# A change to a kernel

A Trainium2 kernel in Tile for eight cores. Each change is traced through the code before it is run; then its result is given, and at the end why.

## The inputs

From the reference program:

~~~python
D_MODEL = 1024
BATCH = 1
SEQ = 512
DEPTH = 1
EPS = 1e-6
POOL_WINDOWS = (2, 4, 8, 16)
POOL_GROUPS = 4
POOL_WIDTH = D_MODEL // 2
POOL_GROUP_DIM = POOL_WIDTH // POOL_GROUPS
DN_HEADS = 8
DN_HEAD_DIM = 128
DN_WIDTH = DN_HEADS * DN_HEAD_DIM
CONV_WIDTH = 4
CHUNK = 64
PEER_HEADS = 8
N_KEYS = 128
N_EXPERTS = N_KEYS * N_KEYS
PEER_TOPK = 16
PEER_HALF = 128
PEER_QUERY_DIM = 2 * PEER_HALF
PEER_BLOCK = 64
SPLIT_POINTS = (
    POOL_WIDTH,
    POOL_WIDTH + 3 * DN_WIDTH,
    POOL_WIDTH + 4 * DN_WIDTH,
    POOL_WIDTH + 4 * DN_WIDTH + DN_HEADS,
    POOL_WIDTH + 4 * DN_WIDTH + 2 * DN_HEADS,
    POOL_WIDTH + 4 * DN_WIDTH + 2 * DN_HEADS + D_MODEL,
)
IN_COLS = POOL_WIDTH + 4 * DN_WIDTH + 2 * DN_HEADS + 2 * D_MODEL
kernel_name = "hybrid_pool_deltanet_peer_block"
_drawn_inputs = setup_float32
def setup_float32(seed: int = 0) -> dict:
    key = jax.random.key(0)
    ks = jax.random.split(key, 20)
    f32 = jnp.float32
    def nrm(k, shape, scale):
        return scale * jax.random.normal(k, shape, f32)
    def gain(k, shape):
        return 1.0 + 0.05 * jax.random.normal(k, shape, f32)
    dt = jnp.exp(jax.random.uniform(ks[7], (DEPTH, DN_HEADS), f32, math.log(1e-3), math.log(1e-1)))
    dt_bias = dt + jnp.log(-jnp.expm1(-dt))
    a_log = jnp.log(jax.random.uniform(ks[8], (DEPTH, DN_HEADS), f32, 1.0, 16.0))
    return {
        "x": jax.random.normal(ks[0], (BATCH, SEQ, D_MODEL), f32),
        "mix_norm_w": gain(ks[1], (DEPTH, D_MODEL)),
        "w_in": nrm(ks[2], (DEPTH, D_MODEL, IN_COLS), D_MODEL ** -0.5),
        "pool_w": nrm(ks[3], (DEPTH, POOL_GROUPS, POOL_GROUP_DIM, POOL_GROUP_DIM), POOL_GROUP_DIM ** -0.5),
        "pool_scale": 1.0 + 0.1 * jax.random.normal(ks[4], (DEPTH, POOL_WIDTH), f32),
        "conv_w": nrm(ks[5], (DEPTH, CONV_WIDTH, 3 * DN_WIDTH), CONV_WIDTH ** -0.5),
        "a_log": a_log,
        "dt_bias": dt_bias,
        "dn_norm_w": gain(ks[6], (DEPTH, DN_HEAD_DIM)),
        "w_pool_up": nrm(ks[9], (DEPTH, POOL_WIDTH, D_MODEL), POOL_WIDTH ** -0.5),
        "w_dn_up": nrm(ks[10], (DEPTH, DN_WIDTH, D_MODEL), DN_WIDTH ** -0.5),
        "w_mix_out": nrm(ks[11], (DEPTH, D_MODEL, D_MODEL), D_MODEL ** -0.5),
        "ffn_norm_w": gain(ks[12], (DEPTH, D_MODEL)),
        "peer_w_query": nrm(ks[13], (DEPTH, D_MODEL, PEER_HEADS * PEER_QUERY_DIM), D_MODEL ** -0.5),
        "peer_keys_1": nrm(ks[14], (DEPTH, PEER_HEADS, N_KEYS, PEER_HALF), PEER_HALF ** -0.5),
        "peer_keys_2": nrm(ks[15], (DEPTH, PEER_HEADS, N_KEYS, PEER_HALF), PEER_HALF ** -0.5),
        "peer_down": nrm(ks[16], (DEPTH, N_EXPERTS, D_MODEL), D_MODEL ** -0.5),
        "peer_up": nrm(ks[17], (DEPTH, N_EXPERTS, D_MODEL), PEER_HEADS ** -0.5),
        "final_norm_w": gain(ks[18], (D_MODEL,)),
    }
def setup_float32(seed=0):
    import zlib
    import numpy as np
    out = dict(_drawn_inputs(seed))
    spreads = {}
    factors = {}
    for name, (base, spread) in spreads.items():
        noise = np.random.default_rng([zlib.crc32(name.encode()), seed]).standard_normal(out[name].shape)
        drawn = base * np.exp(spread * noise) if base else spread * noise
        out[name] = __import__('jax').numpy.asarray(drawn.astype(out[name].dtype))
    for name, factor in factors.items():
        out[name] = (out[name] * factor).astype(out[name].dtype)
    return out
def setup_inputs():
    return {k: jnp.asarray(v).astype(jnp.bfloat16) for k, v in setup_float32(0).items()}
~~~

## The kernel

This version passes the check below. Parts that the changes do not touch are left out, as marked.

~~~python
from collections import deque
import ml_dtypes
import numpy as np
import concourse.bass as bass
import concourse.tile as tile
from concourse import mybir
from concourse.kernels.custom_comms.mesh import tile_mesh_einops_device
F32 = mybir.dt.float32
BF = mybir.dt.bfloat16
U32 = mybir.dt.uint32
ALU = mybir.AluOpType
ACT = mybir.ActivationFunctionType
AX = mybir.AxisListType
ET = mybir.EngineType
NC = 8
GROUPS = [list(range(NC))]
T = 512
D = 1024
TO = T // NC
EPS = 1e-6
NEG = -3.0e38
RECTS = ((0, 1, 16), (1, 1, 8), (2, 2, 5), (4, 4, 3), (8, 8, 1))
NCAND = sum(n * m for _, n, m in RECTS)
LEVELS = (2, 4, 8, 16, 32, 64, 128)
def input_shard_spec():
    return {}
def const_tables():
    i = np.arange(128)
    def bd(b):
        return (i[:, None] // b == i[None, :] // b).astype(np.float32)
# ... lines 31 to 44 left out
    return (pt.astype(ml_dtypes.bfloat16), np.concatenate(cb, 1).astype(ml_dtypes.bfloat16),
            np.concatenate(cf, 1).astype(np.float32), sel.astype(ml_dtypes.bfloat16))
def kernel(tc: tile.TileContext, ins: dict, outs: list) -> None:
    with tc.manual_schedule(engines={ET.PE, ET.Activation, ET.DVE}):
        body(tc, ins, outs)
def body(tc, ins, outs):
# ... lines 51 to 53 left out
    V, S, G, PE = nc.vector, nc.scalar, nc.gpsimd, nc.tensor
# ... lines 55 to 62 left out
    with tc.tile_pool(name="cst", bufs=1) as cst, \
         tc.tile_pool(name="ps", bufs=5, space=bass.MemoryType.PSUM) as psp, \
         tc.tile_pool(name="ps2", bufs=3, space=bass.MemoryType.PSUM) as psq:
        def pst(shape=(128, 512), dt=F32):
            return psp.tile(list(shape), dt, name="ps", tag="ps")
        s2 = tc.tile_pool(name="s2", bufs=1, side="right")
        s2p = s2.__enter__()
        e1_cm = tc.tile_pool(name="e1", bufs=1, side="right")
        e1 = e1_cm.__enter__()
        sw = tc.tile_pool(name="sw", bufs=1, side="right")
        swp = sw.__enter__()
        ep_cm = tc.tile_pool(name="ep", bufs=1)
        ep = ep_cm.__enter__()
        ident = cst.tile([128, 128], BF, name="ident")
        ones_b = cst.tile([128, 512], BF, name="ones_b")
        ones_m = ones_b[:, 0:128]
        V.memset(ones_b[:], 1.0)
        rows = e1.tile([8, 128], BF, name="rows")
        rowc = e1.tile([12, 128], BF, name="rowc")
        rows2 = e1.tile([21, 128], BF, name="rows2")
        x_sb = e1.tile([128, 4, D], BF, name="x_sb", tag="x_sb")
        wh = {key: e1.tile([128, 8, n], BF, name="wh", tag=f"wh{key}")
              for key, n in (("K", 128), ("V", 128), ("Q", 128), ("Z", 128), ("0", 128), ("1", 128), ("P", 66))}
        adt = ep.tile([128, 2], BF, name="adt")
        S.dma_start(out=rows[:], in_=ins["mix_norm_w"][0].rearrange("(k p) -> k p", p=128))
# ... lines 88 to 90 left out
        with tc.manual_schedule(engines={ET.Pool}):
# ... lines 92 to 96 left out
            Pz = ep.tile([128, 7, 4, 64], F32, name="Pz")
        S.preload_act_table_set("natural_log_exp_and_others")
        HB = 512
        def ldw(key, c, o=0, n=128):
            nc.sync.dma_start(out=wh[key][:, :, o:o + n], in_=w_in[:, :, bass.ds(c, n)])
        ldw("P", pid * 64, 0, 64)
# ... lines 103 to 105 left out
        cf = ep.tile([128, 2, 128], F32, name="cf")
# ... lines 107 to 111 left out
        mk = ep.tile([128, 7, 128], BF, name="mk")
# ... lines 113 to 117 left out
        ptab = ep.tile([128, 3, 128], BF, name="ptab")
# ... lines 119 to 123 left out
        downT = cst.tile([128, 8, 16, 128], BF, name="downT")
        hT = cst.tile([128, 8, TO], F32, name="hT")
        x2 = cst.tile([128, 8, 8, TO], BF, name="x2")
        xn2 = cst.tile([128, 8, TO], BF, name="xn2")
        eps_t = cst.tile([128, 1], F32, name="eps_t")
        epq = cst.tile([128, 1], F32, name="epq")
        e16 = cst.tile([128, 1], F32, name="e16")
        wq = cst.tile([128, 8, 256], BF, name="wq")
        keysT = cst.tile([128, 2, 128], BF, name="keysT")
        sel = cst.tile([128, TO], BF, name="sel")
# ... lines 134 to 136 left out
        TT = [ep.tile([128, 384], BF, name=f"TT{n}") for n in range(4)]
        Tm = [t_[:, 0:128] for t_ in TT]
        Tt = [t_[:, 128:256] for t_ in TT]
        dnup = swp.tile([128, 8, D], BF, name="dnup")
        plup = swp.tile([128, 4, D], BF, name="plup")
        plw = swp.tile([64, 8, 128], BF, name="plw")
        mixw = swp.tile([128, 8, D], BF, name="mixw")
        xo = s2p.tile([TO, D], BF, name="xo")
        kst = s2p.tile([128, 2, 128], BF, name="kst")
        dn_d = ins["peer_down"][0].rearrange("(a b) d -> a b d", b=128)
        dsts = {}
        def load_dn(q4, ap):
            nc.sync.dma_start(out=ap, in_=dn_d[:, bass.ds(pid * 16 + q4, 1), :].rearrange("a b d -> a (b d)"))
            dsts[q4] = ap
        def load_early():
            nc.sync.dma_start(out=dnup[:], in_=ins["w_dn_up"][0].rearrange("(k p) n -> p k n", p=128))
            nc.sync.dma_start(out=mixw[:], in_=ins["w_mix_out"][0].rearrange("(k p) n -> p k n", p=128))
            xa = e1.tile([128, 4, D], BF, name="xa", tag="x_sb")
            for q4 in range(4):
                load_dn(q4, xa[:, q4, :])
            nc.sync.dma_start(out=wq[:], in_=ins["peer_w_query"][0].rearrange("(k p) n -> p k n", p=128)[:, :, bass.ds(pid * 256, 256)])
        def load_wh(keys):
            for key in keys:
                t_ = e1.tile([128, 8, 128], BF, name="xw", tag=f"wh{key}")
                V.memset(t_[0:1, 0, 0:2], 0.0)
                load_dn(4 + "KQVZ01".index(key), t_[:].rearrange("p k c -> p (k c)"))
# ... lines 163 to 169 left out
        nxt_unit = [0]
        def bg(n, engs="VA", pool="q", lag=1):
            for u in range(n):
                if nxt_unit[0] >= 32:
                    break
                q4, hh = divmod(nxt_unit[0], 2)
                dst = dsts[q4]
                if pool == "q":
                    p = psq.tile([128, 4, 128], BF, name="psd", tag="psd")
                else:
                    p = pst([128, 4, 128], BF)
                for k in range(4):
                    kk = 4 * hh + k
                    PE.transpose(p[:, k, :], dst[:, kk * 128:(kk + 1) * 128], ident[:])
                def evac(e, p=p, q4=q4, hh=hh):
                    (V.tensor_copy if e == "V" else S.copy)(downT[:, 4 * hh:4 * hh + 4, q4, :], p[:])
                pend.append((evac, engs[nxt_unit[0] % len(engs)]))
                nxt_unit[0] += 1
                while len(pend) > lag:
                    f, e = pend.popleft()
                    f(e)
        def bg_flush():
            while pend:
                f, e = pend.popleft()
                f(e)
        def warm(n, pool="q"):
            for _ in range(n):
                p = pst() if pool == "p" else psq.tile([128, 512], F32, name="psd", tag="psd")
                PE.matmul(p[:], ones_m, ones_b[:], start=True, stop=True)
        vecs = e1.tile([128, 8], F32, name="vecs")
        vecc = e1.tile([128, 12], F32, name="vecc")
        vec2 = cst.tile([128, 21], F32, name="vec2")
        ss1 = e1.tile([128, 4], F32, name="ss1")
        rs1 = e1.tile([128, 4], F32, name="rs1")
        mh = ep.tile([128, 4], F32, name="mh")
        V.memset(mh[:], -0.5)
        xT = ep.tile([128, 8, T], BF, name="xT")
        pre = ep.tile([128, 3, T + 4], BF, name="pre")
        V.memset(pre[:, :, 0:4], 0.0)
        bin1 = ep.tile([128, 8, 3, TO], BF, name="bin1")
        bout1 = s2p.tile([128, 8, 3, TO], BF, name="bout1")
        V.memset(bin1[64:128, :, 2, :], 0.0)
        def ssq(i, a):
            junk = ep.tile([128, D], BF, name="junk", tag="scr", bufs=2)
            if a:
                act(junk[:], x_sb[:, i, :], ACT.Square, accum_out=ss1[:, i:i + 1])
            else:
                V.scalar_tensor_tensor(junk[:], x_sb[:, i, :], 1.0, x_sb[:, i, :], ALU.mult, ALU.mult,
                                       accum_out=ss1[:, i:i + 1])
        xb = {}
        def xtr(i):
            half, i2 = divmod(i, 2)
            for kk in range(2):
                if i2 == 0:
                    xb[half, kk] = pst([128, 4, 256], BF)
                for k in range(4):
                    PE.transpose(xb[half, kk][:, k, i2 * 128:(i2 + 1) * 128],
                                 x_sb[:, i, (4 * kk + k) * 128:(4 * kk + k + 1) * 128], ident[:])
        def xevac(half, engs="VAVAVAVA", o=0):
            for e, kx in zip(engs, (0, 4, 1, 5, 2, 6, 3, 7)[o:]):
                dst = xT[:, kx, half * 256:(half + 1) * 256]
                src = xb[half, kx // 4][:, kx % 4, :]
                if e == "V":
                    V.tensor_scalar(dst, src, vecs[:, kx:kx + 1], None, ALU.mult)
                else:
                    act(dst, src, ACT.Copy, scale=vecs[:, kx:kx + 1])
        def rows_t(src, n, dst):
            p = psq.tile([128, n], BF, name="psd", tag="psd")
            PE.transpose(p[:], src[:], ident[:n, :n])
            V.tensor_copy(dst[:], p[:])
        def rs_of(i, n=1):
            act(rs1[:, i:i + n], ss1[:, i:i + n], ACT.Ln, scale=1.0 / D, bias=eps_t[:])
            act(rs1[:, i:i + n], rs1[:, i:i + n], ACT.Exp, scale=-0.5)
        def scale_x(i, eng):
            eng.tensor_scalar(x_sb[:, i, :], x_sb[:, i, :], rs1[:, i:i + 1], 0.0, ALU.mult, ALU.add)
# ... lines 245 to 267 left out
        diag = ep.tile([128, 12, 128], BF, name="diag")
        def build_diag(j, eng):
            eng.tensor_tensor(diag[:, 4 * j:4 * j + 4, :], ident[:].unsqueeze(1).to_broadcast([128, 4, 128]),
                              vecc[:, 4 * j:4 * j + 4].unsqueeze(2).to_broadcast([128, 4, 128]), ALU.mult)
        load_early()
        bag = {}
        pba = pst([128, 4, 66])
        def pba_mm(n):
            for k in range(8):
                PE.matmul(pba[:, n, :], xT[:, k, n * 128:(n + 1) * 128], wh["P"][:, k, :], start=k == 0, stop=k == 7)
        def proj_items(key, wkey, pool=None):
            def one(k):
                if k == 0:
                    bag[key] = pst([128, T]) if pool else psq.tile([128, T], F32, name="psd", tag="psd")
                PE.matmul(bag[key][:], wh[wkey][:, k, :], xT[:, k, :], start=k == 0, stop=k == 7)
            return [lambda k=k: one(k) for k in range(8)]
        def conv_items(key, j, pool=None):
            def one(t):
                if t == 0:
                    bag[key] = pst([128, T]) if pool else psq.tile([128, T], F32, name="psd", tag="psd")
                PE.matmul(bag[key][:], diag[:, 4 * j + t, :], pre[:, j, 1 + t:1 + t + T], start=t == 0, stop=t == 3)
            return [lambda t=t: one(t) for t in range(4)]
        def run(fs):
            for f in fs:
                f()
        warm(2)
        pba_mm(0)
        pba_mm(1)
        warm(2)
        rows_t(rowc, 12, vecc)
        build_diag(1, G)
# ... lines 299 to 302 left out
        adf = ep.tile([128, 2], F32, name="adf")
        plT = ep.tile([128, 4, 64], BF, name="plT")
        beta = ep.tile([128, 4], F32, name="beta")
        al = ep.tile([128, 4], F32, name="al")
        ab = ep.tile([128, 4], F32, name="ab")
        gg = ep.tile([128, 4], F32, name="gg")
        ea = ep.tile([128, 1], F32, name="ea")
        V.tensor_copy(adf[:], adt[:])
        V.tensor_scalar(al[:], pba[:, :, 65], adf[:, 1:2], None, ALU.add)
        V.scalar_tensor_tensor(ab[:], al[:], -1.0, al[:], ALU.mult, ALU.min)
        run(proj_items("k", "K", 1))
# ... lines 314 to 317 left out
        S.preload_act_table_set("exp_and_others")
        def evac_pre(j, p):
            V.tensor_copy(pre[:, j, 4:], p[:])
        def f2(name):
            return ep.tile([128, T], F32, name=name, tag="f2", bufs=4)
        def tanh_half(p):
            th = f2("th")
            act(th[:], p[:], ACT.Tanh, scale=0.5)
            return th
        QT = ep.tile([128, T], BF, name="QT")
        KT = ep.tile([128, T], BF, name="KT")
        VT = ep.tile([128, T], BF, name="VT")
# ... lines 330 to 332 left out
        V.tensor_copy(gbc[:].rearrange("p (n c) -> p n c", n=4), gg[:].unsqueeze(2).to_broadcast([128, 4, 128]))
        evac_pre(1, bag["k"])
        V.tensor_copy(plT[:], pba[:, :, 0:64])
        V.tensor_scalar(beta[:], beta[:], 1.0, None, ALU.add)
        V.reciprocal(beta[:], beta[:])
        pgc = psq.tile([128, 4], F32, name="psd", tag="psd")
        PE.matmul(pgc[:], triu_f, gg[:], start=True, stop=True)
        pgb = pst()
        for n in range(4):
            PE.matmul(pgb[:, n * 128:(n + 1) * 128], gbc[:, n * 128:(n + 1) * 128], triu_f, start=True, stop=True)
        run(conv_items("ck", 1, 1))
        pck = bag["ck"]
        qi = proj_items("q", "Q")
        run(qi[0:6])
        vi = proj_items("v", "V")
        ngc = ep.tile([128, 4], F32, name="ngc")
        V.tensor_scalar(ngc[:], pgc[:], -1.0, None, ALU.mult)
        Eu = f2("Eu")
        Eb = ep.tile([128, T], BF, name="Eb")
# ... lines 352 to 357 left out
        egc = ep.tile([128, T], BF, name="egc")
        glast = ep.tile([128, 4], F32, name="glast")
        sqk = ep.tile([128, T], BF, name="sqk", tag="sq", bufs=2)
        act(sqk[:], KT[:], ACT.Square)
        pkk = pst()
        for n in range(4):
            c = slice(n * 128, (n + 1) * 128)
            PE.matmul(pkk[:, c], KT[:, c], KT[:, c], start=True, stop=True)
        run(qi[6:8])
        run(vi[0:4])
        pks = pst([128, 4])
        for n in range(4):
            PE.matmul(pks[:, n:n + 1], sqk[:, n * 128:(n + 1) * 128], ones_b[:, 0:1], start=True, stop=True)
        def m4(a):
            return a.unsqueeze(1).to_broadcast([128, 4, 128])
        def v4(a):
            return a.rearrange("p (n c) -> p n c", c=128)
        Lt = ep.tile([128, T], BF, name="Lt")
        Lof = ep.tile([128, 7, T], BF, name="Lof")
        V.tensor_tensor(Lt[:], pkk[:], Eb[:], ALU.mult)
        ksum = ep.tile([128, 4], F32, name="ksum")
        r2k = ep.tile([128, 4], F32, name="r2k")
        nb2 = ep.tile([128, 4], F32, name="nb2")
        rk = ep.tile([128, 4], F32, name="rk")
        vsc = ep.tile([128, 4], F32, name="vsc")
        def lof(eng, li):
            eng.tensor_tensor(v4(Lof[:, li, :]), v4(Lt[:]), m4(mk[:, li, :]), ALU.mult)
        lof(V, 0)
        for li in range(2, 7):
            lof(G, li)
        act(egc[:], pgb[:], ACT.Exp)
        V.tensor_scalar(ksum[:], pks[:], 4.0 * EPS, None, ALU.add)
        V.reciprocal(r2k[:], ksum[:])
        V.scalar_tensor_tensor(nb2[:], r2k[:], -1.0, beta[:], ALU.mult, ALU.mult)
        run(vi[4:8])
        V.tensor_copy(glast[:], pgb[:].rearrange("p (n c) -> p n c", c=128)[:, :, 127])
        G.tensor_tensor(rk[:], ksum[:], mh[:], ALU.pow)
        work = deque()
        def pe_item(f):
            work.append((True, f))
        def x_item(f):
            work.append((False, f))
        def fill(n):
            while work and (n > 0 or not work[0][0]):
                is_pe, f = work.popleft()
                f()
                n -= is_pe
        Pb = Pz[:].rearrange("p a b c -> p (a b c)").bitcast(BF).rearrange("p (a b c) -> p a b c", a=7, b=4)
        bank = {}
        def half(a, par, w):
            return a.rearrange("p (g two w) -> p g two w", two=2, w=w)[:, :, par, :]
        def both(n, w):
            a = TT[n][:, 0:2 * (128 + w)].rearrange("p (a c) -> p a c", a=2)[:, :, 0:128]
            return a.rearrange("p a (g two w) -> p a g two w", two=2, w=w)[:, :, :, 0, :]
        def first(li, pair):
            w, last = LEVELS[li] // 2, li == len(LEVELS) - 1
            for n in pair:
                bank[n] = pst([128, 256])
                PE.matmul(bank[n][:, 0:64], Lof[:, li, n * 128:(n + 1) * 128], half(Tm[n], 0, w), start=True, stop=True)
            for n in pair:
                dst = half(Pb[:, li, n, :], 0, w)
                src = bank[n][:, 0:64].rearrange("p (g w) -> p g w", w=w)
                if n < 2:
                    V.tensor_scalar(dst, src, nb2[:, n:n + 1], None, ALU.mult)
                else:
                    act(dst, src, ACT.Copy, scale=nb2[:, n:n + 1])
        def second(li, pair):
            w, last = LEVELS[li] // 2, li == len(LEVELS) - 1
            for n in pair:
                Pn = Pb[:, li, n, :]
                o = [bank[n][:, 128 + 64 * x:192 + 64 * x] for x in range(2)]
                for x in range(1 if last else 0, 2):
                    if n >= 2:
                        PE.matmul(o[x], ident[:], half((Tm, Tt)[x][n], x, w), start=True, stop=False)
                    if x == 0:
                        PE.matmul(o[0], Tt[n], half(Pn, 0, w), start=n < 2, stop=True)
                    else:
                        PE.matmul(o[1], Pn, half(Tt[n], 1, w), start=n < 2, stop=True)
            for n in pair:
                if last:
                    dst = half(Tt[n], 1, w)
                    src = bank[n][:, 192:256].rearrange("p (g w) -> p g w", w=w)
                else:
                    dst = both(n, w)
                    src = bank[n][:, 128:256].rearrange("p (a g w) -> p a g w", a=2, w=w)
                if n < 2:
                    V.tensor_tensor(dst, src, dst, ALU.add)
                else:
                    act(dst, src, ACT.Copy)
        QD = ep.tile([128, T], BF, name="QD")
        At = ep.tile([128, T], BF, name="At")
        Kd = ep.tile([128, T], BF, name="Kd")
        Kb = ep.tile([128, T], BF, name="Kb")
        Vb = ep.tile([128, T], BF, name="Vb")
        kd = ep.tile([128, 4], F32, name="kd")
        be = ep.tile([128, 4], F32, name="be")
        egl = ep.tile([128, 4], F32, name="egl")
        sqq = ep.tile([128, T], BF, name="sqq", tag="sq", bufs=2)
        zz = ep.tile([128, T], BF, name="zz")
        og = ep.tile([128, T], BF, name="og")
        xoT = s2p.tile([128, 8, TO], BF, name="xoT")
        def f_small():
            act(be[:], ngc[:], ACT.Exp, scale=-1.0)
            act(egl[:], glast[:], ACT.Exp)
            V.tensor_tensor(be[:], be[:], nb2[:], ALU.mult)
            V.tensor_tensor(kd[:], glast[:], ngc[:], ALU.add)
            act(kd[:], kd[:], ACT.Exp)
        def psq_tr(key, src, dt=BF):
            bag[key] = p = psq.tile([128, T], dt, name="psd", tag="psd")
            for n in range(4):
                c = slice(n * 128, (n + 1) * 128)
                PE.transpose(p[:, c], src[:, c], ident[:])
        def f_q3():
            V.scalar_tensor_tensor(QT[:], bag["thq"][:], 1.0, bag["q2"][:], ALU.add, ALU.mult)
            G.tensor_tensor(QD[:], QT[:], egc[:], ALU.mult)
            G.tensor_scalar(sqq[:], QT[:], 128.0 * 128.0 * EPS, 0.0, ALU.mult, ALU.add)
            G.tensor_tensor(sqq[:], sqq[:], QT[:], ALU.mult)
        def f_v3():
            V.scalar_tensor_tensor(VT[:], bag["thv"][:], 1.0, bag["cv"][:], ALU.add, ALU.mult)
            V.scalar_tensor_tensor(vsc[:], rk[:], 0.5, beta[:], ALU.mult, ALU.mult)
        def f_vt2(n):
            c = slice(n * 128, (n + 1) * 128)
            act(Vb[:, c], bag["vt"][:, c], ACT.Copy, scale=vsc[:, n:n + 1])
        def f_kt2(n):
            c = slice(n * 128, (n + 1) * 128)
            if n:
                act(Kb[:, c], bag["kt"][:, c], ACT.Copy, scale=be[:, n:n + 1])
            if n < 3:
                act(Kd[:, c], bag["kt"][:, c], ACT.Copy, scale=kd[:, n:n + 1])
        def f_at():
            bag["at"] = p = psq.tile([128, T], F32, name="psd", tag="psd")
            for n in range(4):
                c = slice(n * 128, (n + 1) * 128)
                PE.matmul(p[:, c], KT[:, c], QT[:, c], start=True, stop=True)
        def f_at2():
            V.tensor_tensor(At[:], bag["at"][:], Eb[:], ALU.mult)
        def f_vecs():
            p = psq.tile([128, 21], BF, name="psd", tag="psd")
            PE.transpose(p[:], rows2[:], ident[:21, :21])
            V.tensor_copy(vec2[:], p[:])
            V.tensor_scalar(vec2[:, DNW:DNW + 1], vec2[:, DNW:DNW + 1], 0.5, None, ALU.mult)
        def f_gate(j):
            act(bin1[:, :, j, :], bag[f"g{j}"][:].rearrange("p (s t) -> p s t", s=8), ACT.Tanh, scale=0.5)
        def f_pool():
            bag["pool"] = p = psq.tile([64, T], F32, name="psd", tag="psd")
            for n in range(4):
                c = slice(n * 128, (n + 1) * 128)
                PE.matmul(p[:, c], plT[:, n, :], ptab[:, min(n, 1), :], start=True, stop=n == 0)
                if n:
                    PE.matmul(p[:, c], plT[:, n - 1, :], ptab[:, 2, :], start=False, stop=True)
        def f_zz():
            V.scalar_tensor_tensor(zz[:], bag["thz"][:], 1.0, bag["z"][:], ALU.add, ALU.mult)
        def f_xo():
            pxo = psq.tile([128, 8, TO], BF, name="psd", tag="psd")
            for k in range(8):
                PE.transpose(pxo[:, k, :], xo[:, k * 128:(k + 1) * 128], ident[:TO, :TO])
            V.tensor_copy(xoT[:], pxo[:])
        def f_keys():
            pkt = psq.tile([128, 2, 128], BF, name="psd", tag="psd")
            for half_ in range(2):
                PE.transpose(pkt[:, half_, :], kst[:, half_, :], ident[:])
            S.copy(keysT[:], pkt[:])
        def seq(pes, xs):
            xs = dict(xs)
            for i, f in enumerate(pes):
                pe_item(f)
                if i in xs:
                    x_item(xs[i])
        def later(f, *a):
            return lambda: f(*a)
        pe_item(lambda: psq_tr("kt", KT))
        x_item(f_small)
        seq(conv_items("q2", 0), {})
        x_item(lambda: bag.update(thq=tanh_half(bag["q2"])))
        x_item(lambda: evac_pre(2, bag["v"]))
        seq(proj_items("z", "Z"), {0: later(f_kt2, 0), 1: f_q3, 2: later(f_kt2, 1), 4: later(f_kt2, 2), 6: later(f_kt2, 3)})
        seq(conv_items("cv", 2), {0: lambda: bag.update(thz=tanh_half(bag["z"])), 2: f_zz})
        pe_item(f_at)
        x_item(lambda: bag.update(thv=tanh_half(bag["cv"])))
        pe_item(f_pool)
        x_item(f_v3)
        pe_item(f_vecs)
        x_item(f_at2)
        g0, g1 = proj_items("g0", "0"), proj_items("g1", "1")
        seq(g0[0:4], {0: lambda: S.copy(bin1[0:64, :, 2, :], bag["pool"][:].rearrange("p (s t) -> p s t", s=8))})
        pe_item(lambda: psq_tr("vt", VT))
        seq(g0[4:8], {n: later(f_vt2, n) for n in range(4)})
        seq(g1, {0: later(f_gate, 0)})
        x_item(later(f_gate, 1))
        pe_item(f_xo)
        pe_item(f_keys)
        PA, PB = (0, 2), (1, 3)
        for li in range(len(LEVELS)):
            first(li, PA)
            if li:
                second(li - 1, PB)
            if li < 1:
                lof(V, li + 1)
                S.copy(pre[:, 0, 4:], bag["q"][:])
            fill(2)
            second(li, PA)
            first(li, PB)
            fill(2)
        second(len(LEVELS) - 1, PB)
        Wt = [None] * 4
        for n in range(1, 4):
            c = slice(n * 128, (n + 1) * 128)
            pw = pst([128, 128])
            PE.matmul(pw[:], Kb[:, c], Tt[n], start=True, stop=True)
            t_ = ep.tile([128, 128], BF, name="Wt", tag=f"Wt{n}")
            act(t_[:], pw[:], ACT.Copy)
            Wt[n] = t_
        St = ep.tile([128, 128], F32, name="St")
        Sb = None
        oS = ep.tile([128, T], F32, name="oS")
        osq = ep.tile([128, T], BF, name="osq", tag="sq2", bufs=1)
        rob = ep.tile([128, T], BF, name="rob", tag="sq3", bufs=1)
        def pv_start(n):
            p = pst([128, 128])
            PE.matmul(p[:], Tt[n], Vb[:, n * 128:(n + 1) * 128], start=True, stop=n == 0)
            return p
        def left():
            return len([1 for w_ in work if w_[0]])
        def onorm(c, part):
            if part == 0:
                bag["pn"] = pn = psq.tile([128, T], F32, name="psd", tag="psd")
                PE.matmul(pn[:, c], ones_m, sqq[:, c], start=True, stop=False)
                PE.matmul(pn[:, c], ones_m, osq[:, c], start=False, stop=True)
                return
            ro = f2("ro")
            act(ro[:, c], bag["pn"][:, c], ACT.Ln, scale=1.0 / 128, bias=epq[:])
            act(rob[:, c], ro[:, c], ACT.Exp, scale=-0.5)
            V.tensor_tensor(og[:, c], oS[:, c], rob[:, c], ALU.mult)
        def left():
            return len([1 for w_ in work if w_[0]])
# ... lines 593 to 596 left out
        for n in range(4):
            c = slice(n * 128, (n + 1) * 128)
            po = pst([128, 128])
            if n:
                PE.matmul(pvn[:], Wt[n][:], Sb[:], start=False, stop=True)
                PE.matmul(po[:], Sb[:], QD[:, c], start=True, stop=False)
            vn = ep.tile([128, 128], BF, name="vn", tag="vn", bufs=2)
# ... lines 604 to 611 left out
            if n < 3:
                pkv = pst([128, 128])
                PE.matmul(pkv[:], Kd[:, c], vn[:], start=True, stop=True)
            PE.matmul(po[:], vn[:], At[:, c], start=n == 0, stop=True)
            if n < 3:
                Sn = ep.tile([128, 128], BF, name="Sb", tag="Sb2", bufs=2)
                if n == 0:
                    V.tensor_copy(Sn[:], pkv[:])
                    S.copy(St[:], pkv[:])
                else:
                    V.scalar_tensor_tensor(Sn[:], St[:], egl[:, n:n + 1], pkv[:], ALU.mult, ALU.add)
                    V.scalar_tensor_tensor(St[:], St[:], egl[:, n:n + 1], pkv[:], ALU.mult, ALU.add)
# ... lines 624 to 627 left out
                if n == 2:
                    bg(2, "AV", "q")
                if n == 1:
                    S.preload_act_table_set("natural_log_exp_and_others")
                    tile_mesh_einops_device(tc, bout1[:].rearrange("p s j t -> p s (j t)"),
                                            bin1[:].rearrange("p s j t -> p (s j t)"),
                                            rearrange="R p (S c) -> S p R c", replica_groups=GROUPS)
        act(osq[:, 384:], po[:], ACT.Square)
        V.scalar_tensor_tensor(oS[:, 384:], po[:], vec2[:, DNW:DNW + 1], zz[:, 384:], ALU.mult, ALU.mult)
        onorm(slice(0, 384), 1)
        onorm(slice(384, 512), 0)
        warm(3, "p")
        ypT = s2p.tile([128, 4, TO], BF, name="ypT")
        pyp = pst([128, 4, TO])
        for g in range(4):
            for h in range(2):
                PE.matmul(pyp[:, g, :], plw[:, 2 * g + h, :], bout1[0:64, 2 * g + h, 2, :], start=h == 0, stop=h == 1)
        V.tensor_tensor(ypT[:], pyp[:], vec2[:, PSC:PSC + 4].unsqueeze(2).to_broadcast([128, 4, TO]), ALU.mult)
        onorm(slice(384, 512), 1)
        load_wh("01")
        pya = pst([128, 8, TO])
        for m in range(8):
            for g in range(4):
                PE.matmul(pya[:, m, :], plup[:, g, m * 128:(m + 1) * 128], ypT[:, g, :], start=g == 0, stop=g == 3)
        ya = s2p.tile([128, 8, TO], F32, name="ya", tag="sf", bufs=2)
        V.scalar_tensor_tensor(ya[:], bout1[:, :, 0, :], 1.0, pya[:], ALU.add, ALU.mult)
        oT = s2p.tile([128, 8, TO], BF, name="oT")
        tile_mesh_einops_device(tc, oT[:], og[:], rearrange="R p (S c) -> S p R c", replica_groups=GROUPS)
        ep_cm.__exit__(None, None, None)
        late_cm = tc.tile_pool(name="late", bufs=1, reuse_waits="tile")
        lp = late_cm.__enter__()
        aT = lp.tile([128, 16, 4, 8, TO // 4], BF, name="aT")
        grs = [lp.tile([128, 8, 16, TO // 4], BF, name=f"gr{i}") for i in range(4)]
        def h4(a, h):
            return a[:, 4 * h:4 * h + 4]
        for q4 in range(10, 16):
            ap = grs[(q4 - 10) // 2][:].rearrange("p r j t -> p (r j t)")[:, (q4 % 2) * D:(q4 % 2) * D + D]
            V.memset(ap[0:1, 0:2], 0.0)
            load_dn(q4, ap)
        yb = s2p.tile([128, 8, TO], F32, name="yb", tag="sf", bufs=2)
        mg = s2p.tile([128, 8, TO], BF, name="mg")
        for h in range(2):
            pyb = pst([128, 4, TO])
            for m in range(4 * h, 4 * h + 4):
                for k in range(8):
# ... lines 673 to 675 left out
        hsq = s2p.tile([128, 8, TO], BF, name="hsq")
        hw = s2p.tile([128, 8, TO], F32, name="hw", tag="sf", bufs=2)
        phs = [pst([128, 4, TO]) for _ in range(2)]
        for kh in range(2):
            for m in range(8):
                for k in range(4 * kh, 4 * kh + 4):
                    PE.matmul(phs[m // 4][:, m % 4, :], mixw[:, k, m * 128:(m + 1) * 128], mg[:, k, :],
                              start=k == 0 and m % 4 == 0, stop=k == 7 and m % 4 == 3)
        for h in range(2):
            ph = phs[h]
            V.scalar_tensor_tensor(h4(hT, h), ph[:], 0.5, h4(xoT, h), ALU.mult, ALU.add)
            act(h4(hsq, h), h4(hT, h), ACT.Square)
        for h in range(2):
            V.tensor_tensor(h4(hw, h), h4(hT, h), vec2[:, W2 + 4 * h:W2 + 4 * h + 4].unsqueeze(2).to_broadcast([128, 4, TO]), ALU.mult)
        pss = pst([128, TO])
        for k in range(8):
            PE.matmul(pss[:], ones_m, hsq[:, k, :], start=k == 0, stop=k == 7)
        r2 = s2p.tile([128, TO], F32, name="r2")
        act(r2[:], pss[:], ACT.Ln, scale=1.0 / D, bias=eps_t[:])
        act(r2[:], r2[:], ACT.Exp, scale=-0.5)
        V.tensor_tensor(xn2[:], hw[:], r2[:].unsqueeze(1).to_broadcast([128, 8, TO]), ALU.mult)
        tile_mesh_einops_device(tc, x2[:].rearrange("p r k t -> p r (k t)"), xn2[:].rearrange("p k t -> p (k t)"),
                                repeat="R p c -> S p R c", replica_groups=GROUPS)
        S.preload_act_table_set("gelu_and_others")
        bg(10, "AV", "p", 3)
        warm(5)
        sw.__exit__(None, None, None)
        ub_cm = tc.tile_pool(name="ub", bufs=1, side="right", reuse_waits="tile")
        ub = ub_cm.__enter__()
        upw = ub.tile([128, 16, D], BF, name="upw")
        rt_cm = tc.tile_pool(name="rt", bufs=1, reuse_waits="tile")
        lt = rt_cm.__enter__()
        up_d = ins["peer_up"][0].rearrange("(a b) d -> a b d", b=128)
        iok = lt.tile([128, 128], U32, name="iok")
        G.iota(iok[:], pattern=[[1, 128]], base=0, channel_multiplier=0)
        iorep = lt.tile([128, 128, 16], BF, name="iorep")
        G.iota(iorep[:], pattern=[[1, 128], [0, 16]], base=0, channel_multiplier=0, allow_small_or_imprecise_dtypes=True)
        qT = lt.tile([128, 2, T], BF, name="qT")
        for half in range(2):
            p = pst([128, 8, TO])
            for k in range(8):
                PE.matmul(p[:], wq[:, k, half * 128:half * 128 + 128], x2[:, :, k, :], start=k == 0, stop=k == 7)
            src = p[:].rearrange("p r t -> p (r t)")
            if half:
                V.tensor_copy(qT[:, half, :], src)
            else:
                S.copy(qT[:, half, :], src)
        psc = [pst([128, 4, 128]), pst([128, 4, 128])]
        for half in range(2):
            for n in range(4):
# ... lines 726 to 729 left out
        s_emb = lt.tile([128, 2, 4, 128], U32, name="s_emb")
# ... lines 731 to 733 left out
        NP = 4
        PT = TO // NP
        dj = [0]
        def down(n=1):
            for _ in range(n):
                j = dj[0]
                if j >= 16:
                    return
                dj[0] += 1
                p = pst([128, 8, TO])
                for k in range(8):
                    PE.matmul(p[:], downT[:, k, j, :], x2[:, :, k, :], start=k == 0, stop=k == 7)
                    if k % 4 == 3 and nxt_unit[0] < 32:
                        bg(1, "A", "q", 1)
                if nxt_unit[0] >= 32:
                    bg_flush()
                act(aT[:, j].rearrange("p n r t -> p r n t"), p[:].rearrange("p r (n t) -> p r n t", n=NP), ACT.Gelu)
        v16 = lt.tile([128, 2, 4, 16], F32, name="v16")
        tmp = lt.tile([128, 2, 4, 128], F32, name="tmp")
# ... lines 753 to 760 left out
        ib = lt.tile([128, 2, 4, 16], U32, name="ib")
        vm = lt.tile([128, 2, 4, 16], F32, name="vm")
# ... lines 763 to 768 left out
        cand = lt.tile([128, 4, NCAND], F32, name="cand")
        cidx = lt.tile([128, 4, NCAND], U32, name="cidx")
        off = 0
        for k0, n, m in RECTS:
            def rect(a):
                return a[:, :, off:off + n * m].rearrange("p h (a b) -> p h a b", b=m)
            def fst(a):
                return a[:, 0, :, k0:k0 + n].unsqueeze(3).to_broadcast([128, 4, n, m])
            def snd(a):
                return a[:, 1, :, 0:m].unsqueeze(2).to_broadcast([128, 4, n, m])
# ... lines 779 to 783 left out
        w16 = lt.tile([128, 4, 16], F32, name="w16")
# ... lines 785 to 791 left out
        scu = lt.tile([128, 4, 16], U32, name="scu")
        V.tensor_scalar(scu[:], wu, 0xFFFFC000, 0, ALU.bitwise_and, ALU.bitwise_or)
        ii = lt.tile([128, 2, 4, 16], U32, name="ii")
        V.tensor_scalar(ii[:, 0], wu, 7, 127, ALU.logical_shift_right, ALU.bitwise_and)
        V.tensor_scalar(ii[:, 1], wu, 127, 0, ALU.bitwise_and, ALU.bitwise_or)
        r3 = lt.tile([128, 3, 4, 16], BF, name="r3")
        V.tensor_copy(r3[:, 0:2], ii[:])
        ex = lt.tile([128, 4, 16], F32, name="ex")
        zs = lt.tile([128, 4], F32, name="zs")
        down(4)
        act(ex[:], scu[:].bitcast(F32), ACT.Exp, bias=e16[:])
        S.preload_act_table_set("gelu_and_others")
# ... lines 804 to 806 left out
        r3d = lt.tile([128, 8, 3, 16], BF, name="r3d")
        for b in range(2):
            V.tensor_copy(r3d[:, b::2], r3[:].rearrange("p a n k -> p n a k"))
        land = lt.tile([128, 8, 3, 16], BF, name="land")
        tile_mesh_einops_device(tc, land[:].rearrange("p r a k -> p r (a k)"), r3d[:].rearrange("p s a k -> p (s a k)"),
                                rearrange="R p (S c) -> S p R c", replica_groups=GROUPS)
        down(2)
        landc = lt.tile([128, 3, 8, 16], BF, name="landc")
        V.tensor_copy(landc[:].rearrange("p a r k -> p r a k"), land[:])
        p3 = pst([128, 3, TO])
        for a in range(3):
            PE.matmul(p3[:, a, :], landc[:, a].rearrange("p r k -> p (r k)"), sel[:], start=True, stop=True)
        rT = lt.tile([128, 3, TO], BF, name="rT")
        V.tensor_copy(rT[:], p3[:])
        gr = []
        def mulA(pc, js):
            for j in js:
                V.tensor_tensor(aT[:, j, pc], aT[:, j, pc], gr[pc][:, :, j, :], ALU.mult)
        hots = {}
        def onehots(pc):
            ts = slice(pc * PT, (pc + 1) * PT)
            o1 = lt.tile([128, 128, PT], BF, name="o1", tag="o1", bufs=2)
            o2 = lt.tile([128, 128, PT], BF, name="o2", tag="o2", bufs=2)
            def bc(a):
                return rT[:, a, ts].unsqueeze(1).to_broadcast([128, 128, PT])
            V.tensor_tensor(o1[:], iorep[:], bc(0), ALU.is_equal)
            V.tensor_tensor(o2[:], iorep[:], bc(1), ALU.is_equal)
            V.tensor_tensor(o2[:], o2[:], bc(2), ALU.mult)
            hots[pc] = (o1, o2)
        def gate_piece(pc):
            o1, o2 = hots[pc]
            gs = lt.tile([128, 128, PT], BF, name="gs", tag="gs", bufs=2)
            for t0 in range(0, PT, 4):
                p = psq.tile([128, 4, 128], F32, name="psd", tag="psd")
                for t in range(4):
                    PE.matmul(p[:, t, :], o1[:, :, t0 + t], o2[:, :, t0 + t], start=True, stop=True)
                S.copy(gs[:, :, t0:t0 + 4].rearrange("p i t -> p t i"), p[:])
            tile_mesh_einops_device(tc, grs[pc][:].rearrange("p r j t -> p r (j t)"),
                                    gs[:].rearrange("p i t -> p (i t)"),
                                    rearrange="R p (S c) -> S p R c", replica_groups=GROUPS)
            gr.append(grs[pc])
        onehots(0)
        onehots(1)
        down(2)
        gate_piece(0)
        onehots(2)
        down(1)
        gate_piece(1)
        onehots(3)
        down(2)
        gate_piece(2)
        down(2)
        gate_piece(3)
        n0 = dj[0]
        mulA(0, range(n0))
        mulA(1, range(n0))
        down(16)
        mulA(2, range(n0))
        for j in range(n0, 16):
            for pc in range(3):
                mulA(pc, [j])
        S.preload_act_table_set("natural_log_exp_and_others")
        rt_cm.__exit__(None, None, None)
        l2_cm = tc.tile_pool(name="l2", bufs=1, reuse_waits="tile")
        l2 = l2_cm.__enter__()
        hf = l2.tile([128, 8, TO], F32, name="hf")
        hfw = l2.tile([128, 8, TO], F32, name="hfw")
        class Part:
            pass
        def part_new(p0, p1, tag, gs):
            q = Part()
            q.p0, q.p1, q.n, q.tp = p0, p1, p1 - p0, (p1 - p0) * PT
            q.t = slice(p0 * PT, p1 * PT)
            q.gs = gs
            q.ys = [l2.tile([128, 8, gs, q.tp], BF, name=f"ys{tag}{g}") for g in range(8 // gs)]
            q.yr = [l2.tile([128, 8, gs, q.tp], BF, name=f"yr{tag}{g}") for g in range(8 // gs)]
            q.tag = tag
            return q
        def up(q, m):
            p = pst([128, q.n, 8, PT])
            for j in range(16):
                PE.matmul(p[:], upw[:, j, m * 128:(m + 1) * 128], aT[:, j, q.p0:q.p1], start=j == 0, stop=j == 15)
            src = p[:].rearrange("p n r t -> p r n t")
            dst = q.ys[m // q.gs][:, :, m % q.gs, :].rearrange("p r (n t) -> p r n t", n=q.n)
            if m % 2:
                V.tensor_copy(dst, src)
            else:
                S.copy(dst, src)
        def send(q, g):
            tile_mesh_einops_device(tc, q.yr[g][:].rearrange("p r m t -> p r (m t)"),
                                    q.ys[g][:].rearrange("p s m t -> p (s m t)"),
                                    rearrange="R p (S c) -> S p R c", replica_groups=GROUPS)
        def reduce(q, g):
            gs = q.gs
            p = pst([128, gs, q.tp])
            for r in range(8):
                PE.matmul(p[:], ident[:], q.yr[g][:, r], start=r == 0, stop=r == 7)
            ms = slice(gs * g, gs * g + gs)
            V.tensor_tensor(hf[:, ms, q.t], p[:], hT[:, ms, q.t], ALU.add)
            if g == 0:
                q.fsq = l2.tile([128, 8, q.tp], BF, name=f"fsq{q.tag}")
            act(q.fsq[:, ms], hf[:, ms, q.t], ACT.Square)
            V.tensor_tensor(hfw[:, ms, q.t], hf[:, ms, q.t],
                            vec2[:, WF + gs * g:WF + gs * g + gs].unsqueeze(2).to_broadcast([128, gs, q.tp]), ALU.mult)
        def norm(q):
            pf = pst([128, q.tp])
            for k in range(8):
                PE.matmul(pf[:], ones_m, q.fsq[:, k, :], start=k == 0, stop=k == 7)
            rf = l2.tile([128, q.tp], F32, name=f"rf{q.tag}")
            act(rf[:], pf[:], ACT.Ln, scale=1.0 / D, bias=eps_t[:])
            act(rf[:], rf[:], ACT.Exp, scale=-0.5)
            q.of = l2.tile([128, 8, q.tp], BF, name=f"of{q.tag}")
            V.tensor_tensor(q.of[:], hfw[:, :, q.t], rf[:].unsqueeze(1).to_broadcast([128, 8, q.tp]), ALU.mult)
        def finish_part(q):
            pof = [pst([q.tp, 4, 128], BF) for _ in range(2)]
            for k in range(8):
                PE.transpose(pof[k // 4][:, k % 4, :], q.of[:, k, :], ident[:])
            oo = l2.tile([q.tp, D], BF, name=f"oo{q.tag}")
            V.tensor_copy(oo[:, 0:512], pof[0][:].rearrange("p k d -> p (k d)"))
            S.copy(oo[:, 512:], pof[1][:].rearrange("p k d -> p (k d)"))
            q.oall = oall = l2.tile([q.tp, 8, D], BF, name=f"oall{q.tag}")
            tile_mesh_einops_device(tc, oall[:], oo[:], repeat="R p c -> S p R c", replica_groups=GROUPS)
        def store(q, eng):
            eng.dma_start(out=out.rearrange("(r p) d -> p r d", p=TO)[q.t], in_=q.oall[:])
        A = part_new(0, 3, "a", 4)
        B = part_new(3, 4, "b", 8)
# ... lines 933 to 949 left out
        send(B, 0)
        warm(10)
        reduce(B, 0)
        store(A, S)
        warm(2)
        norm(B)
        warm(3)
# ... lines 957 to 964 left out
~~~

## The check

Each version is built for the chip and then run in the instruction-level simulator with its race detector on. The run must end, and the outputs must be finite and agree with the reference within bounds. A version can fail by a data race, a semaphore race, a deadlock, NaN or inf, wrong values, a read of memory that it has not written, or a refusal by the build. The simulator fills memory that was never written with NaN and refuses most reads of bytes that still belong to an earlier tile. Tile gives a tile its slot at its first write; tiles of one tag take their slots in the order in which the code first writes them, while other ready work may be reordered; a deadlock over slots is found when the kernel is built. The race detector takes semaphore waits and drains, with what follows from them, as order. Queue order serves between TensorE's matmuls and transposes, except in the row-tile case below; on another engine it does not order a compute instruction's write after an earlier compute instruction's read, whatever the distance. It also counts as data races, when nothing orders them, two engines on one PSUM bank and 32-partition quadrant, reads included; two matmuls from different row tiles of one tiling mode into one bank and quadrant; and two Pool instructions in which different Q7 cores both read or both write the same 16 partitions, the cores being counted from each operand's start partition. A wait on an engine's compute instruction covers its earlier compute instructions. Most reads of SBUF or PSUM bytes last written under another tensor's name are refused, padding included.

## Change 1, to the kernel above

~~~diff
--- before.py
+++ after.py
@@ -386,6 +386,7 @@
         for li in range(2, 7):
             lof(G, li)
         act(egc[:], pgb[:], ACT.Exp)
+        S.copy(pre[:, 0, 4:], bag["q"][:])
         V.tensor_scalar(ksum[:], pks[:], 4.0 * EPS, None, ALU.add)
         V.reciprocal(r2k[:], ksum[:])
         V.scalar_tensor_tensor(nb2[:], r2k[:], -1.0, beta[:], ALU.mult, ALU.mult)
@@ -462,8 +463,8 @@
             V.tensor_tensor(be[:], be[:], nb2[:], ALU.mult)
             V.tensor_tensor(kd[:], glast[:], ngc[:], ALU.add)
             act(kd[:], kd[:], ACT.Exp)
-        def psq_tr(key, src, dt=BF):
-            bag[key] = p = psq.tile([128, T], dt, name="psd", tag="psd")
+        def psq_tr(key, src, p=None):
+            bag[key] = p = p or psq.tile([128, T], BF, name="psd", tag="psd")
             for n in range(4):
                 c = slice(n * 128, (n + 1) * 128)
                 PE.transpose(p[:, c], src[:, c], ident[:])
@@ -485,7 +486,7 @@
             if n < 3:
                 act(Kd[:, c], bag["kt"][:, c], ACT.Copy, scale=kd[:, n:n + 1])
         def f_at():
-            bag["at"] = p = psq.tile([128, T], F32, name="psd", tag="psd")
+            bag["at"] = p = pst()
             for n in range(4):
                 c = slice(n * 128, (n + 1) * 128)
                 PE.matmul(p[:, c], KT[:, c], QT[:, c], start=True, stop=True)
@@ -499,7 +500,7 @@
         def f_gate(j):
             act(bin1[:, :, j, :], bag[f"g{j}"][:].rearrange("p (s t) -> p s t", s=8), ACT.Tanh, scale=0.5)
         def f_pool():
-            bag["pool"] = p = psq.tile([64, T], F32, name="psd", tag="psd")
+            bag["pool"] = p = pst([64, T])
             for n in range(4):
                 c = slice(n * 128, (n + 1) * 128)
                 PE.matmul(p[:, c], plT[:, n, :], ptab[:, min(n, 1), :], start=True, stop=n == 0)
@@ -529,19 +530,18 @@
         x_item(f_small)
         seq(conv_items("q2", 0), {})
         x_item(lambda: bag.update(thq=tanh_half(bag["q2"])))
-        x_item(lambda: evac_pre(2, bag["v"]))
         seq(proj_items("z", "Z"), {0: later(f_kt2, 0), 1: f_q3, 2: later(f_kt2, 1), 4: later(f_kt2, 2), 6: later(f_kt2, 3)})
         seq(conv_items("cv", 2), {0: lambda: bag.update(thz=tanh_half(bag["z"])), 2: f_zz})
         pe_item(f_at)
         x_item(lambda: bag.update(thv=tanh_half(bag["cv"])))
         pe_item(f_pool)
-        x_item(f_v3)
-        pe_item(f_vecs)
         x_item(f_at2)
         g0, g1 = proj_items("g0", "0"), proj_items("g1", "1")
-        seq(g0[0:4], {0: lambda: S.copy(bin1[0:64, :, 2, :], bag["pool"][:].rearrange("p (s t) -> p s t", s=8))})
-        pe_item(lambda: psq_tr("vt", VT))
-        seq(g0[4:8], {n: later(f_vt2, n) for n in range(4)})
+        x_item(f_v3)
+        seq(g0[0:2], {0: lambda: S.copy(bin1[0:64, :, 2, :], bag["pool"][:].rearrange("p (s t) -> p s t", s=8))})
+        pe_item(lambda: psq_tr("vt", VT, pst((128, T), BF)))
+        seq(g0[2:8], {n: later(f_vt2, n) for n in range(4)})
+        pe_item(f_vecs)
         seq(g1, {0: later(f_gate, 0)})
         x_item(later(f_gate, 1))
         pe_item(f_xo)
@@ -553,7 +553,7 @@
                 second(li - 1, PB)
             if li < 1:
                 lof(V, li + 1)
-                S.copy(pre[:, 0, 4:], bag["q"][:])
+                evac_pre(2, bag["v"])
             fill(2)
             second(li, PA)
             first(li, PB)
@@ -613,6 +613,8 @@
                 pkv = pst([128, 128])
                 PE.matmul(pkv[:], Kd[:, c], vn[:], start=True, stop=True)
             PE.matmul(po[:], vn[:], At[:, c], start=n == 0, stop=True)
+            if n == 3:
+                bg(3, "A", "p", 9)
             if n < 3:
                 Sn = ep.tile([128, 128], BF, name="Sb", tag="Sb2", bufs=2)
                 if n == 0:
@@ -636,7 +638,6 @@
         V.scalar_tensor_tensor(oS[:, 384:], po[:], vec2[:, DNW:DNW + 1], zz[:, 384:], ALU.mult, ALU.mult)
         onorm(slice(0, 384), 1)
         onorm(slice(384, 512), 0)
-        warm(3, "p")
         ypT = s2p.tile([128, 4, TO], BF, name="ypT")
         pyp = pst([128, 4, TO])
         for g in range(4):
@@ -645,6 +646,7 @@
         V.tensor_tensor(ypT[:], pyp[:], vec2[:, PSC:PSC + 4].unsqueeze(2).to_broadcast([128, 4, TO]), ALU.mult)
         onorm(slice(384, 512), 1)
         load_wh("01")
+        bg_flush()
         pya = pst([128, 8, TO])
         for m in range(8):
             for g in range(4):
@@ -687,6 +689,7 @@
             act(h4(hsq, h), h4(hT, h), ACT.Square)
         for h in range(2):
             V.tensor_tensor(h4(hw, h), h4(hT, h), vec2[:, W2 + 4 * h:W2 + 4 * h + 4].unsqueeze(2).to_broadcast([128, 4, TO]), ALU.mult)
+        bg(2, "VA", "p", 9)
         pss = pst([128, TO])
         for k in range(8):
             PE.matmul(pss[:], ones_m, hsq[:, k, :], start=k == 0, stop=k == 7)
@@ -697,8 +700,7 @@
         tile_mesh_einops_device(tc, x2[:].rearrange("p r k t -> p r (k t)"), xn2[:].rearrange("p k t -> p (k t)"),
                                 repeat="R p c -> S p R c", replica_groups=GROUPS)
         S.preload_act_table_set("gelu_and_others")
-        bg(10, "AV", "p", 3)
-        warm(5)
+        bg(18, "VAV", "p", 3)
         sw.__exit__(None, None, None)
         ub_cm = tc.tile_pool(name="ub", bufs=1, side="right", reuse_waits="tile")
         ub = ub_cm.__enter__()
@@ -734,6 +736,7 @@
         NP = 4
         PT = TO // NP
         dj = [0]
+        gq = deque()
         def down(n=1):
             for _ in range(n):
                 j = dj[0]
@@ -743,10 +746,13 @@
                 p = pst([128, 8, TO])
                 for k in range(8):
                     PE.matmul(p[:], downT[:, k, j, :], x2[:, :, k, :], start=k == 0, stop=k == 7)
-                    if k % 4 == 3 and nxt_unit[0] < 32:
-                        bg(1, "A", "q", 1)
-                if nxt_unit[0] >= 32:
-                    bg_flush()
+                    if k % 4 == 3:
+                        if gq:
+                            gq.popleft()()
+                        elif nxt_unit[0] < 32:
+                            bg(1, "A", "q", 1)
+                        else:
+                            bg_flush()
                 act(aT[:, j].rearrange("p n r t -> p r n t"), p[:].rearrange("p r (n t) -> p r n t", n=NP), ACT.Gelu)
         v16 = lt.tile([128, 2, 4, 16], F32, name="v16")
         tmp = lt.tile([128, 2, 4, 128], F32, name="tmp")
@@ -836,27 +842,31 @@
         def gate_piece(pc):
             o1, o2 = hots[pc]
             gs = lt.tile([128, 128, PT], BF, name="gs", tag="gs", bufs=2)
-            for t0 in range(0, PT, 4):
+            def group(t0):
                 p = psq.tile([128, 4, 128], F32, name="psd", tag="psd")
                 for t in range(4):
                     PE.matmul(p[:, t, :], o1[:, :, t0 + t], o2[:, :, t0 + t], start=True, stop=True)
                 S.copy(gs[:, :, t0:t0 + 4].rearrange("p i t -> p t i"), p[:])
-            tile_mesh_einops_device(tc, grs[pc][:].rearrange("p r j t -> p r (j t)"),
-                                    gs[:].rearrange("p i t -> p (i t)"),
-                                    rearrange="R p (S c) -> S p R c", replica_groups=GROUPS)
+                if t0 + 4 == PT:
+                    tile_mesh_einops_device(tc, grs[pc][:].rearrange("p r j t -> p r (j t)"),
+                                            gs[:].rearrange("p i t -> p (i t)"),
+                                            rearrange="R p (S c) -> S p R c", replica_groups=GROUPS)
             gr.append(grs[pc])
+            gq.extend((lambda t0=t0: group(t0)) for t0 in range(0, PT, 4))
         onehots(0)
         onehots(1)
         down(2)
         gate_piece(0)
         onehots(2)
-        down(1)
+        down(2)
         gate_piece(1)
         onehots(3)
         down(2)
         gate_piece(2)
         down(2)
         gate_piece(3)
+        down(2)
+        bg_flush()
         n0 = dj[0]
         mulA(0, range(n0))
         mulA(1, range(n0))
~~~

### Trace

1. The diff in order:
 - `S.copy(pre[:, 0, 4:], bag["q"][:])` moves up, behind the `egc` activation (psq bank of q).
 - `psq_tr` takes an optional tile.
 - `f_at` and `f_pool` move from tag `psd` (3 slots) to `ps` (5 slots).
 - Work list: `evac_pre(2, ...)` leaves it, `f_at2` now precedes `f_v3`, `vt` moves earlier and into `ps`, `f_vecs` moves behind g0.
 - `evac_pre(2, bag["v"])` now sits in the li = 0 trip.
 - At n == 3, `bg(3, "A", "p", 9)` is added; `warm(3, "p")` goes and a `bg_flush()` follows `load_wh("01")`.
 - `bg(2, "VA", "p", 9)` comes before `pss`; `bg(18, "VAV", "p", 3)` replaces `bg(10, ...)` and `warm(5)`.
 - `down` pops from a new queue `gq` first; `gate_piece` queues its four groups; `down(1)` becomes `down(2)`, and a `down(2)` and a `bg_flush()` are added.

2. Is q complete at its moved copy? `run(qi[0:6])` and `run(qi[6:8])` both stand above the `egc` line, so k = 7 with `stop` has been issued. The reader of `pre[:, 0, 4:]` is conv q2 in the work list, later. Columns 0 to 3 come from `V.memset(pre[:, :, 0:4], 0.0)`. A ScalarE read of PSUM into bf16 SBUF is legal. For v, `run(vi[4:8])` also comes before the loop, and conv `cv` reads `pre[:, 2]` only at PE item 14. Both moves keep writer before reader.

3. psq slots. Order of first writes: pgc, q, v, kt, q2, z, cv, g0, vecs, g1, xo, keys. kt comes in the first `fill(2)`, after pgc, q and v have had their readers issued. cv is written after `f_kt2(3)` (behind z[6]) and `f_q3` (behind z[1]), so at most z and cv remain. g0 comes after `f_v3`, the last reader of cv. vecs is copied within its own item; g0 stays until `f_gate(0)` behind g1[0], making g0, vecs, g1 at most. Three slots suffice.

4. ps slots in the solver loop. Each fill takes two PE items: kt = 1, q2 = 2–5, z = 6–13, cv = 14–17, at = 18, pool = 19, g0[0:2] = 20–21, vt = 22, g0[2:8] = 23–28, vecs = 29.
 - li = 4: PA's two banks, then at; `second(4, PA)` ends those two; PB takes two. Fill 10 writes pool, reads at by `f_at2`, then copies pool after g0[0].
 - li = 5: PA two banks, PB's old pair ended, vt written in fill 11. PB takes two; `f_vt2(0)` and `f_vt2(1)` run in fill 12.
 - li = 6: PA takes two while vt and PB(5) stay: 1 + 2 + 2 = 5 of 5. Then `second(5, PB)` frees two, and fill 13 runs `f_vt2(2)` and `f_vt2(3)`.
 Every reader that frees a slot is issued before the write that needs it, even if slots go round in strict order. `[64, T]` fp32 is 2048 bytes per partition, one bank; vt is bf16, as a transpose of bf16 requires.

5. Is `vec2` written before use? `f_vecs` is item 29, while the loop runs 28. The first read, through `DNW`, belongs to the chunk loop, partly left out (593–596, 604–611, 624–627). The printed code needs `f_gate(1)`, behind item 37, before the mesh at n == 1, so the unseen fills drain at least nine items by then, and vecs is the first of them. Nothing printed contradicts the order, though the exact place of the n = 0 read is unseen.

6. Do the held units exhaust ps around n == 3? `bg(2, "AV", "q")` leaves unit 1 pending in psq. `bg(3, "A", "p", 9)` writes units 2, 3, 4 in ps with none evacuated. With po that is 4; pyp is the fifth, and the n = 2 and pvn banks have had their readers issued. po is read by `osq` and `oS` before pyp is needed, and ypT reads pyp. Then `bg_flush()` precedes pya. In psq, unit 1 and two successive `pn` tiles are at most three. Units 2–4 read q4 = 1, 2, loaded by `load_early`.

7. Later units. `bg(2)` makes units 5 and 6: phs has been read by the `hT` lines, so two units plus pss are live. `bg(18)` makes 7 to 24; with lag 3, before each new tile 3 are pending, so 4 are live at the peak. Three stay: with the two `p` tiles of qT this is 5, and psc follows once both are copied. q4 reaches 12; rows 10–15 are loaded above into `grs`, rows 8 and 9 by `load_wh("01")`; the calls for K, Q, V, Z are left out. The PE stalls on those loads, which depend only on earlier work.

8. Does the mesh into `grs[pc]` overtake unit reads, now that `gq` goes first? After unit 24, seven remain. `down(4)` gives eight points: seven `bg(1, "A", "q", 1)` and one `bg_flush()`. All 32 units are evacuated before `gate_piece(0)` is reached. `down` for j = 0 needs units 0 and 1, long done; no j outruns its units.

9. Are all groups popped? PT = 16, so each piece queues 4 groups, and each `down` pops two (k = 3, 7). The printed calls are 4 + 2 + 2 + 2 + 2 + 2 + 2 = 16, exactly the limit `j >= 16`; the last `down(2)`, j = 14 and 15, pops piece 3's four groups and its mesh is sent. Then n0 = 16, `down(16)` returns, and `mulA` covers all j for pieces 0–2. A further `down` in a left-out line would strand a piece; none is printed, and the count fits without one.

10. The one-hot tiles: `onehots(2)` now writes the third `o1` (bufs=2) before the matmuls on the first are written in the code. Can that lock? The write waits on VectorE for the release of o1 #0, after group(t0) of piece 0. Those matmuls lie in the following `down(2)` and need `onehots(0)`, downT, x2, a psq slot freed by `S.copy`, and a ps slot freed by ScalarE Gelu. None of these waits on a VectorE instruction behind `onehots(2)`; `rT` was copied earlier. So PE and ScalarE go on and the slot comes free. The same holds for `onehots(3)` against piece 1. gs #2 waits only for mesh 0, whose send was issued in the previous down. The order per engine has no cycle.

11. Mixing banks: a group's `start=True` matmuls run inside down's open accumulation. The Trainium skill's PSUM page says `first_mm` clears bits only in its own 2 KiB bank, and psq and ps tiles hold separate banks. The open sum survives.

12. Weighing: the riskiest new access is the third o1 write ahead of the first tile's reads, closed by `down(2)` needing nothing later from VectorE. Next come the exact 16-down budget and the vec2 order, each resting partly on unseen lines. No fault was followed to a failure, so the forecast is a pass.

Verdict before the run: it passes the check (chance of passing: 80 in 100).

### Result

The version passed the check.

## Why change 1 passed

A near version deadlocked:

~~~text
concourse.bass_interp.DeadlockException: Deadlock detected!
Tile ps_1168 (needed by I-1169, InstMatmult from kernel.py::694) is waiting for a slot of tag 'ps' (without tag= or offset=, a tile's tag is its name) of pool 'ps' (bufs=5); all of that tag's slots are held by ps_1158, ps_1163, ps_904, ps_909, ps_914.
If the tiles on a line above must be live at the same time, raise bufs= for their tag or give some of them another tag.
Core 0, ins I-1170, InstMatmult from kernel.py::694 deadlocked waiting for instruction I-1169, InstMatmult from kernel.py::694 to start in instruction I-1170
[cut]
~~~

From that version to this one:

~~~diff
--- before.py
+++ after.py
@@ -647,4 +647,5 @@
         onorm(slice(384, 512), 1)
         load_wh("01")
+        bg_flush()
         pya = pst([128, 8, TO])
         for m in range(8):
~~~

The near version sticks at `pss = pst([128, TO])`, behind `bg(2, "VA", "p", 9)`. Tag `ps` has five slots. `bg` evacuates only while `len(pend) > lag`. At n == 3 units 2, 3 and 4 take three slots; with unit 1, four evacuations are pending, so lag 9 pops none. The added `bg_flush()` behind `load_wh("01")` issues them all before `pya`. The later `bg(2)` then holds only units 5 and 6, and `pss` is a third tile.

The near version differs by that one line. Its message says ps_1168 waits while ps_904, ps_909, ps_914, ps_1158 and ps_1163 hold all five slots. By the hunk headers, line 694 of the near version is the matmul into `pss`, so ps_1168 is `pss`. Ids five apart fit one tile and four transposes: ps_1158 and ps_1163 are units 5 and 6, issued directly before `pss`, and ps_904, ps_909 and ps_914 are units 2 to 4, the three that the printed code still holds in `ps`. Six evacuations pending is still under lag 9, and the first pop comes in `bg(18, "VAV", "p", 3)`. In program order those copies stand behind the `r2` activation, which needs `pss`: a cycle. `phs` alone still fitted there, 3 + 2 = 5.

The rule comes from the message and the code: a tile needs a free slot of its tag at its first write, and a unit's slot comes free only after its copy.

On a chip. No chip run of this version is shown, and a pass in the simulator leaves that open.

The trace in hindsight. The forecast was right. Steps 6 and 7 decided it: units 2 to 4 are held, "Then `bg_flush()` precedes pya", and later "two units plus pss are live". Step 12 nevertheless ranked the third `o1` write as riskiest.

Step 10 is false in one place: gs #2 waits for mesh 0, "whose send was issued in the previous down". Mesh 0 goes out in the `down(2)` after `gate_piece(0)`; piece 2's gs is first written two `down(2)` calls later. Step 7's "before each new tile 3 are pending" does not hold for unit 7, before which only units 5 and 6 are pending; the peak of 4 stands.

Recounts agree: 14 fills of two take 28 items, vecs is 29, the calls of `down` sum to 16, and seven units remain after 24. Steps 5, 6, 7 and 9 leaned partly on left-out lines; the pass settles their doubts for this build, the `vec2` order and the 16-down budget among them.

To carry over. Where a change raises the lag of deferred PSUM evacuations, count the unevacuated tiles across successive calls up to the next pop or flush, and add the tiles needed in between, against the tag's `bufs`.
